# A change to a kernel

A Trainium2 kernel in raw Bass. Each change is traced through the code before it is run; then its result is given, and at the end why.

## The inputs

From the reference program:

~~~python
D_MODEL = 1024
BATCH = 1
SEQ = 2048
DEPTH = 2
CHUNK = 64
D_MIX = D_MODEL
HEAD_DIM = 64
ATT_WIDTH = D_MIX // 2
ATT_HEADS = ATT_WIDTH // HEAD_DIM
ATT_KV_HEADS = ATT_HEADS // 4
ATT_GROUP = ATT_HEADS // ATT_KV_HEADS
KV_WIDTH = ATT_KV_HEADS * HEAD_DIM
WINDOW = 128
WINDOW_CHUNKS = WINDOW // CHUNK
POOL_WIDTH = D_MIX // 4
POOL_WINDOWS = (2, 4, 8, 16)
POOL_GROUPS = len(POOL_WINDOWS)
POOL_GROUP_DIM = POOL_WIDTH // POOL_GROUPS
RET_WIDTH = D_MIX // 4
RET_HEADS = RET_WIDTH // HEAD_DIM
ROPE_BASE = 10000.0
IN_SIZES = (ATT_WIDTH, KV_WIDTH, KV_WIDTH, POOL_WIDTH, RET_WIDTH, RET_WIDTH, RET_WIDTH, RET_WIDTH)
D_IN = sum(IN_SIZES)
IN_SPLITS = [int(s) for s in np.cumsum(IN_SIZES)[:-1]]
N_EXPERTS = 32
N_EXPERT_GROUPS = 8
EXPERTS_PER_GROUP = N_EXPERTS // N_EXPERT_GROUPS
TOP_K = 2
D_EXPERT = D_MODEL // 2
EPS = 1e-6
kernel_name = "hybrid_swa_pool_retention_grouped_moe"
_drawn_inputs = setup_inputs
def setup_inputs(seed: int = 0) -> dict:
    key = jax.random.key(seed)
    ks = jax.random.split(key, 16)
    f32 = jnp.float32
    n = lambda k, shape, sc: jax.random.normal(k, shape, f32) * sc
    return {
        "x": n(ks[0], (BATCH, SEQ, D_MODEL), 1.0),
        "norm_mix": 1.0 + n(ks[1], (DEPTH, D_MODEL), 0.1),
        "w_in": n(ks[2], (DEPTH, D_MODEL, D_IN), D_MODEL ** -0.5),
        "q_norm": 1.0 + n(ks[3], (DEPTH, HEAD_DIM), 0.1),
        "k_norm": 1.0 + n(ks[4], (DEPTH, HEAD_DIM), 0.1),
        "sinks": n(ks[5], (DEPTH, ATT_HEADS), 0.5),
        "pool_w": n(ks[6], (DEPTH, POOL_GROUPS, POOL_GROUP_DIM, POOL_GROUP_DIM), POOL_GROUP_DIM ** -0.5),
        "pool_scale": 1.0 + n(ks[7], (DEPTH, POOL_WIDTH), 0.1),
        "w_out": n(ks[8], (DEPTH, D_MIX, D_MODEL), 0.5 * D_MIX ** -0.5),
        "norm_ffn": 1.0 + n(ks[9], (DEPTH, D_MODEL), 0.1),
        "router_w": n(ks[10], (D_MODEL, N_EXPERTS), D_MODEL ** -0.5),
        "router_b": n(ks[11], (N_EXPERTS,), 0.01),
        "w_gate": n(ks[12], (DEPTH, N_EXPERTS, D_MODEL, D_EXPERT), D_MODEL ** -0.5),
        "w_up": n(ks[13], (DEPTH, N_EXPERTS, D_MODEL, D_EXPERT), D_MODEL ** -0.5),
        "w_down": n(ks[14], (DEPTH, N_EXPERTS, D_EXPERT, D_MODEL), 0.5 * D_EXPERT ** -0.5),
    }
def setup_inputs(seed=0):
    import zlib
    import numpy as np
    out = dict(_drawn_inputs(seed))
    spreads = {}
    factors = {'sinks': 6.636}
    for name, (base, spread) in spreads.items():
        noise = np.random.default_rng([zlib.crc32(name.encode()), seed]).standard_normal(out[name].shape)
        drawn = base * np.exp(spread * noise) if base else spread * noise
        out[name] = __import__('jax').numpy.asarray(drawn.astype(out[name].dtype))
    for name, factor in factors.items():
        out[name] = (out[name] * factor).astype(out[name].dtype)
    return out
~~~

## The kernel

This version passes the check below. Parts that the changes do not touch are left out, as marked.

~~~python
from contextlib import ExitStack
import numpy as np
import concourse.bass as bass
from concourse import mybir
P = 128
SEQ, D, DEPTH = 2048, 1024, 2
TILES = SEQ // P
DC = D // P
DIN = 2048
HD = 64
QW, KVW, UW, RW = 512, 128, 256, 256
Q0, K0, V0 = 0, QW, QW + KVW
U0 = V0 + KVW
RQ0 = U0 + UW
RV0, RG0 = RQ0 + 2 * RW, RQ0 + 3 * RW
# ... lines 16 to 25 stand in the diff
EPS = 1e-6
BIG = 1e30
FIRST = 4096
ARENA = 25024
WINDOWS = (2, 4, 8, 16)
F32 = mybir.dt.float32
I32 = mybir.dt.int32
U32 = mybir.dt.uint32
ALU = mybir.AluOpType
ACT = mybir.ActivationFunctionType
X = mybir.AxisListType.X
CONSTS = {}
_at = 0
# ... lines 39 to 45 stand in the diff
def constant_arrays():
    c = np.zeros((P, NCONST), np.float64)
    def put(name, a):
        at, n = CONSTS[name]
        c[:, at:at + n] = np.asarray(a, np.float64).reshape(P, n)
    i, j = np.arange(P)[:, None], np.arange(P)[None, :]
    put("ident", i == j)
    put("before", i < j)
    put("ones", np.ones((P, P)))
    put("causal", i <= j)
    cur, first, prev = (np.zeros((P, 4, P)) for _ in range(3))
# ... lines 57 to 68 left out
    put("gamma", g)
    put("rev8", np.tile(8 - np.arange(8), (P, 1)))
    put("rev32", np.tile(32 - np.arange(32), (P, 1)))
    put("slot0", np.tile(STRIDE * np.arange(NE), (P, 1)))
    put("thr", np.tile(np.arange(ROUNDS), (P, 1)))
    put("keys", np.tile(32 - np.arange(32) + FIRST * 32 * (np.arange(32) == 0), (P, 1)))
    put("place32", np.tile(np.arange(32), (P, 1)))
# ... lines 76 to 88 stand in the diff
    both = lambda a: np.concatenate([a, a], 1)[:, :, None]
    per_chunk = lambda a: a.reshape(DEPTH, -1, P).transpose(0, 2, 1)
    heads = sinks.reshape(DEPTH, 2, 2, 2).transpose(0, 2, 3, 1)
    heads = np.broadcast_to(heads[:, :, None, :, :, None], (DEPTH, 2, 64, 2, 2, 2)).reshape(DEPTH, P, 8)
    maps = pool_w.reshape(DEPTH, 2, 2, 64, 64).transpose(0, 2, 3, 1, 4).reshape(DEPTH, P, P)
    router = np.broadcast_to(router_w.reshape(DC, P, NE).transpose(1, 0, 2).reshape(1, P, DC * NE), (DEPTH, P, DC * NE))
# ... lines 95 to 104 stand in the diff
        def sem(name):
            return ctx.enter_context(nc.semaphore(name))
        bank = [ctx.enter_context(nc.psum_tensor(f"bank{i}", [P, 512], F32)) for i in range(8)]
        bA, bB, bC, bD, bE, bF, bIP0, bIP1 = bank
        bIP = [bIP0, bIP1]
        cst = sb("cst", NCONST)
        def const(name, p0=0, p1=P):
            at, n = CONSTS[name]
            return cst[p0:p1, at:at + n]
        ident, before, ones, causal = (const(n) for n in ("ident", "before", "ones", "causal"))
        pool_cur = const("pool_cur").rearrange("p (g n) -> p g n", g=4)
        pool_first = const("pool_first").rearrange("p (g n) -> p g n", g=4)
        pool_prev = const("pool_prev").rearrange("p (g n) -> p g n", g=4)
        wts = sb("wts", 24576)
# ... lines 119 to 143 stand in the diff
        arena = sb("arena", ARENA)
        used = {"mix": 0, "moe": 0}
        def part(phase, n):
            at = used[phase]
            used[phase] = at + n
            assert used[phase] <= ARENA, used
            return arena[:, at:at + n]
        xf = [part("mix", D) for _ in range(2)]
        xr = [part("mix", D) for _ in range(2)]
        hn, hT = part("mix", D), part("mix", D).rearrange("p (d n) -> p d n", d=DC)
        proj = [part("mix", DIN) for _ in range(2)]
        h2n, h2T = part("mix", D), part("mix", D).rearrange("p (d n) -> p d n", d=DC)
        sq, qn, kn = part("mix", 640), part("mix", 512), part("mix", 256)
        rk = part("mix", 512)
        rtmp = part("mix", 1024).rearrange("p (n h d) -> p n h d", n=4, h=8)
        rt = [part("mix", 512).rearrange("p (n h d) -> p n h d", n=2, h=8) for _ in range(2)]
        qT = part("mix", 512).rearrange("p (g c j n) -> p g c j n", g=2, c=2, j=2)
        kTr = part("mix", 512).rearrange("p (g c r n) -> p g c r n", g=2, c=2, r=2)
        rT = part("mix", 512).rearrange("p (j n) -> p j n", j=4)
        pr = part("mix", 1024).rearrange("p (a g n) -> p a g n", a=2, g=4)
        prT = part("mix", 1024).rearrange("p (a g n) -> p a g n", a=2, g=4)
        v0w = [part("mix", 128) for _ in range(2)]
        upv = [part("mix", 256) for _ in range(2)]
        iT = part("mix", 512).rearrange("p (h n) -> p h n", h=4)
# ... lines 168 to 171 left out
        yc = part("mix", 256)
        squares = part("mix", 512).bitcast(mybir.dt.bfloat16)
        eg, sg = part("mix", 256), part("mix", 256)
        mixT = part("mix", D).rearrange("p (d n) -> p d n", d=DC)
        es, sc, bi, mb, mb2 = (part("mix", 32) for _ in range(5))
        r32, oh1, oh2, pick, slots, junk = (part("mix", 32) for _ in range(6))
        g2, g2n = part("mix", 16).rearrange("p (g k) -> p g k", g=8), part("mix", 16).rearrange("p (g k) -> p g k", g=8)
        g8 = [part("mix", 8) for _ in range(6)]
# ... lines 180 to 188 stand in the diff
        xf_full, xr_full, rt_full = ([sem(f"{n}_full{b}") for b in range(2)] for n in ("xf", "xr", "rt"))
# ... lines 190 to 196 stand in the diff
        qkT_ready, rT_ready, pe_scores = sem("qkT_ready"), sem("rT_ready"), sem("pe_scores")
        neg_max, exp_done, probs_ready = sem("neg_max"), sem("exp_done"), sem("probs_ready")
        inner_ready, pe_h2T, h2T_ready, pe_router = sem("inner_ready"), sem("pe_h2T"), sem("h2T_ready"), sem("pe_router")
        pe_ykv, kvd_read, ysq_ready, z_ready = sem("pe_ykv"), sem("kvd_read"), sem("ysq_ready"), sem("z_ready")
        exp_gate, silu_ready, yc_ready = sem("exp_gate"), sem("silu_ready"), sem("yc_ready")
        pe_pT, pT_ready, pe_lin, pool_ready = sem("pe_pT"), sem("pT_ready"), sem("pe_lin"), sem("pool_ready")
        pe_ycT, ycT_ready, pe_pv, attn_ready = sem("pe_ycT"), sem("ycT_ready"), sem("pe_pv"), sem("attn_ready")
        vw_ready = sem("vw_ready")
        pe_oproj, x_new = sem("pe_oproj"), sem("x_new")
        sumsq_2, h2n_ready = sem("sumsq_2"), sem("h2n_ready")
        exp_router, picks_ready, pe_rank = sem("exp_router"), sem("picks_ready"), sem("pe_rank")
        rank_read = sem("rank_read")
        slots_ready = sem("slots_ready")
        passed = sem("passed")
# ... lines 211 to 221 stand in the diff
            return (bC, bD, bE)[n // 3][:, (n % 3) * w:(n % 3) * w + w]
# ... lines 223 to 232 stand in the diff
        def steps(e, run):
            run(0, 0, True, False, False)
            run(1, 1, True, True, False)
# ... lines 236 to 254 left out
        def rows(t):
            return bass.ds(t * P, P)
        @block.sync
        def _(e):
# ... lines 259 to 266 stand in the diff
                    with e.If(l == 0):
                        e.dma_start(dst, x[rows(t), :]).then_inc(full, 16)
                    with e.Else():
                        e.dma_start(dst, out[rows(t), :]).then_inc(full, 16)
                def load_par():
                    e.dma_start(par[:, :], small[bass.ds(l, 1)].rearrange("o p n -> p (o n)")).then_inc(par_full, 16)
# ... lines 273 to 275 left out
                wait_alone(e, down_done, h0 * 2 + 1)
# ... lines 277 to 279 left out
                wait_alone(e, down_done, h0 * 2 + 2)
                with e.If(l > 0):
                    load_par()
                    wait_alone(e, x_adds, h0 * 2 + 1)
                    e.dma_start(xf[0], out[rows(0), :]).then_inc(xf_full[0], 16)
                def rest():
# ... lines 286 to 289 left out
                    with e.If(l == 0):
                        wait_alone(e, x_adds, 1)
                        for k in range(PADS // P):
                            e.dma_start(hrows[SEQ + k * P:SEQ + (k + 1) * P, :], h2n).then_inc(pad_rows, 16)
                            e.dma_start(out[SEQ + k * P:SEQ + (k + 1) * P, :], h2n).then_inc(pad_rows, 16)
                    e.dma_start(table.rearrange("(p n) k -> p (n k)", p=P),
                                pads_d.rearrange("(p n) k -> p (n k)", p=P)).then_inc(table_clear, 16)
                def step(s, b, front, back, tail):
                    t0 = l * TILES + s
                    if tail:
                        wait_alone(e, h2n_ready, t0 - 1)
                        e.dma_start(hrows[rows(s - 2), :], h2n).then_inc(h_stored, 16)
# ... lines 302 to 317 left out
                    if back:
                        wait_alone(e, x_new, t0 * 2)
                        e.dma_start(out[rows(s - 1), :], xr[1 - b]).then_inc(x_stored, 16)
# ... lines 321 to 329 stand in the diff
                        src = w_down[bass.ds(l, 1), bass.ds(i, 1), k * 256:(k + 1) * 256, :]
                        e.dma_start(wexp[:, b, 2, k * 2048:(k + 1) * 2048].rearrange("p (f c) -> p f c", f=2),
                                    src.rearrange("o u (f p) c -> p (o u f) c", p=P)).then_inc(w_full[2][b], 16)
                steps(e, step)
                R = read_rounds(e, l)
# ... lines 335 to 360 stand in the diff
            e.wait_ge(table_clear, DEPTH * 16)
            e.wait_ge(pad_rows, PADS // P * 32)
        @block.gpsimd
        def _(e):
            e.memset(h2n, 0.0)
            for k in range(2):
                e.memset(v0w[k], 0.0)
# ... lines 368 to 373 stand in the diff
            e.reg_mov(turns, 0)
            with e.Fori(0, DEPTH) as l:
                def step(s, b, front, back, tail):
# ... lines 377 to 383 left out
                    if tail:
                        wait_alone(e, slots_ready, t0 - 1)
                        for k in range(2):
                            e.indirect_dma_start(
                                table, bass.IndirectOffsetOnAxis(ap=sloti[b][:, k:k + 1].bitcast(U32), axis=0),
                                pay[b][:, 2 * k:2 * k + 2], None).then_inc(slots_written, 16)
                    if front:
                        wait_alone(e, proj_ready, t0 * 4 + 3)
                        wait_alone(e, rt_full[b], half_count(l, s, b))
                        src = proj[b][:, RQ0:RQ0 + 512].rearrange("p (h k d) -> p h k d", h=8, k=2)
# ... lines 394 to 415 left out
                    if tail:
                        wait_alone(e, slots_written, (t0 - 1) * 32)
                        e.nop().then_inc(slots_free, 1)
                steps(e, step)
                R = read_rounds(e, l)
                wait_alone(e, h_stored, (l + 1) * TILES * 16)
                wait_alone(e, x_stored, (l + 1) * TILES * 16)
                e.wait_ge(pad_rows, PADS // P * 32)
                with e.Fori(0, R):
# ... lines 425 to 465 stand in the diff
                    for i in (NE - 2, NE - 1):
                        add(i, i % 2, WIDTHS[i])
                    e.reg_add(halves, halves, NE // 2)
                    e.reg_add(turns, turns, 1)
        @block.scalar
        def _(e):
            halves = e.alloc_register("act_halves")
            e.reg_mov(halves, 0)
            turns = e.alloc_register("act_turns")
            e.reg_mov(turns, 0)
            a = nc.scalar.activation
            with e.Fori(0, DEPTH) as l:
# ... lines 478 to 482 left out
                def step(s, b, front, back, tail):
                    t0 = l * TILES + s
                    o = 1 - b
                    if back:
# ... lines 487 to 490 left out
                        a(kTr[:, :, :, o], bD[:, 0:256].rearrange("p (g c n) -> p g c n", g=2, c=2), ACT.Copy,
                          scale=kg).then_inc(qkT_ready, 1)
                        e.wait_ge(proj_ready, t0 * 4)
                        a(eg, proj[o][:, RG0:RG0 + RW], ACT.Exp, scale=-1.0).then_inc(exp_gate, 1)
                    if front:
# ... lines 496 to 499 left out
                        a(proj[b][:, 0:512], bIP0[:, :], ACT.Copy).then_inc(proj_ready, 1)
                    if back:
                        e.wait_ge(neg_max, t0)
                        for k in range(2):
                            for g in range(4):
                                n = 4 * k + g
                                a(pr[:, k, g], (bC, bD)[k][:, g * P:(g + 1) * P], ACT.Exp, bias=stat[:, 16 + n:17 + n],
                                  scale=1.0, accum_out=stat[:, 24 + n:25 + n])
                        a(stat[:, 40:48], stat[:, 32:40], ACT.Exp).then_inc(exp_done, 1)
                    if front:
                        e.wait_ge(proj_psum, t0 * 4 + 2)
                        a(proj[b][:, 512:1024], bIP1[:, :], ACT.Copy).then_inc(proj_ready, 1)
                    if tail:
                        e.wait_ge(pe_router, t0 - 1)
                        a(es, bA[:, 0:32], ACT.Exp, scale=-1.0).then_inc(exp_router, 1)
# ... lines 515 to 519 left out
                    if front:
                        e.wait_ge(proj_psum, t0 * 4 + 3)
                        a(proj[b][:, 1024:1536], bIP0[:, :], ACT.Copy).then_inc(proj_ready, 1)
# ... lines 523 to 531 left out
                    if front:
                        e.wait_ge(proj_psum, t0 * 4 + 4)
                        a(proj[b][:, 1536:2048], bIP1[:, :], ACT.Copy).then_inc(proj_ready, 1)
                    if back:
                        e.wait_ge(pe_pv, t0)
                        a(mixT[:, 0:4].rearrange("p j n -> p (j n)"), bF[:, :], ACT.Copy).then_inc(attn_ready, 1)
                        e.wait_ge(x_new, t0 * 2)
                        a(squares, xr[o], ACT.Square, accum_out=stat[:, 4:5]).then_inc(sumsq_2, 1)
                steps(e, step)
# ... lines 541 to 573 stand in the diff
        def _(e):
            v = nc.vector
            e.nop().then_inc(rank_read, 1)
# ... lines 577 to 585 stand in the diff
                v.tensor_scalar(val, src, 1.0 / n, EPS, ALU.mult, ALU.add)
                e.drain()
                v.tensor_scalar(t.bitcast(I32), val.bitcast(I32), 1, None, ALU.logical_shift_right)
                e.drain()
                v.tensor_scalar(y.bitcast(I32), t.bitcast(I32), -1.0, float(0x5f3759df), ALU.mult, ALU.add)
# ... lines 591 to 598 left out
            def bc(ap, shape):
                return ap.to_broadcast(shape)
# ... lines 601 to 603 left out
            e.wait_ge(consts_full, 16)
            with e.Fori(0, DEPTH) as l:
# ... lines 606 to 619 left out
                e.wait_ge(x_adds, e.snap(halves) * 2 + 1)
                hn_of(0, 0)
                def step(s, b, front, back, tail):
# ... lines 623 to 655 left out
                    if back:
# ... lines 657 to 667 left out
                        v.tensor_tensor(pr.rearrange("p a g n -> p (a g) n"), pr.rearrange("p a g n -> p (a g) n"),
                                        bc(stat[:, 24:32].unsqueeze(2), [P, 8, P]), ALU.mult).then_inc(probs_ready, 1)
# ... lines 670 to 707 left out
                    if back:
                        for k in range(2):
# ... lines 710 to 713 left out
                            v.tensor_tensor(xr[o][:, cols], xr[o][:, cols], bIP[k][:, :], ALU.add).then_inc(x_new, 1)
# ... lines 715 to 718 left out
                        if isinstance(s, int) and s == 1:
                            e.wait_ge(pad_rows, PADS // P * 32)
# ... lines 721 to 732 left out
                def route(l, s, b):
# ... lines 734 to 762 left out
                    v.tensor_tensor(pick, oh1, oh2, ALU.add).then_inc(picks_ready, 1)
# ... lines 764 to 767 left out
                    v.tensor_tensor(stat[:, 3:4], stat[:, 6:7], stat[:, 7:8], ALU.add)
# ... lines 769 to 771 left out
                def place(l, s, b):
                    t0 = l * TILES + s
                    e.wait_ge(slots_free, t0 - 1)
                    v.tensor_scalar(pay[b][:, :].bitcast(F32).rearrange("p (k c) -> p k c", k=2)[:, :, 1], stat[:, 6:8],
# ... lines 776 to 782 stand in the diff
                    v.tensor_tensor(base[:, :], bA[:, 64:96], base[:, :], ALU.add)
                    v.tensor_tensor_reduce(junk, oh1, slots, 1.0, 0.0, ALU.mult, ALU.add, slotf[:, 0:1])
                    e.drain()
# ... lines 786 to 792 stand in the diff
                e.drain()
                v.scalar_tensor_tensor(out=keys[:, :], in0=base[:, :], scalar=32.0, in1=const("keys"), op0=ALU.mult, op1=ALU.add)
                e.drain()
                v.tensor_tensor_reduce(junk, keys[:, :], ident[:, 0:32], 1.0, 0.0, ALU.mult, ALU.add, ranks[:, 0:1])
                e.drain()
                v.tensor_scalar(junk, keys[:, :], ranks[:, 0:1], None, ALU.is_gt)
# ... lines 799 to 809 left out
                v.tensor_tensor(junk, junk, const("per_width"), ALU.mult)
                e.drain()
                v.tensor_tensor(junk, junk, const("offset"), ALU.subtract)
                e.drain()
                v.tensor_reduce(count[:, 0:1], junk, X, ALU.max)
                e.drain()
                v.tensor_scalar(junk[:, 0:ROUNDS], const("thr"), count[:, 0:1], None, ALU.is_lt)
                e.drain()
                v.tensor_reduce(count[:, 1:2], junk[:, 0:ROUNDS], X, ALU.add)
                e.drain()
                v.tensor_copy(rounds[:, :], count[:, 1:2]).then_inc(rounds_ready, 1)
# ... lines 821 to 836 stand in the diff
                        v.tensor_tensor(hTm[:, 1:3], sgm[:, 1:3], bD[:, 0:3 * w].rearrange("p (k n) -> p k n", n=w)[:, 0::2],
# ... lines 838 to 859 stand in the diff
                    o = 1 - b
                    first = isinstance(s, int) and s == 1
                    def chunk(n, part=(0, DC)):
                        if not front:
                            return
                        if part[0] == 0:
# ... lines 866 to 900 left out
                    if back:
                        e.wait_ge(qkT_ready, t0)
                        for g in range(2):
                            for c in range(2):
                                for a in range(2):
                                    ph = slice(64 * a, 64 * a + 64)
                                    q = qT[ph, g, c].rearrange("p j n -> p (j n)")
                                    at = (2 * g + c) * P
                                    dst = (bC, bD)[a]
                                    if c == 0:
                                        f = kTr[ph, g].rearrange("p c r n -> p (c r) n")
                                        keys = f[:, o:4 - o:3 - 2 * o]
                                    else:
                                        keys = kTr[ph, g, :, o]
# ... lines 915 to 989 left out
                    if tail:
                        e.wait_ge(picks_ready, t0 - 1)
                        mm(bA[:, 32:64], before, pick, start=True, stop=True)
                        mm(bA[:, 64:96], ones, pick, start=True, stop=True).then_inc(pe_rank, 1)
# ... lines 994 to 1014 left out
                steps(e, step)
                e.wait_ge(keys_ready, l + 1)
                mm(bB[:, 0:64], ones, hot_keys[:, :], start=True, stop=True).then_inc(pe_order, 1)
                R = read_rounds(e, l)
                e.wait_ge(x_new, (l + 1) * TILES * 2)
# ... lines 1020 to 1073 stand in the diff
                                for d in range(4, DC):
# ... lines 1075 to 1097 stand in the diff
    from concourse.bass_utils import run_bass_kernel_spmd
    nc = bacc.Bacc("TRN2", target_bir_lowering=False, num_devices=1)
    inputs = {name: np.ascontiguousarray(a) for name, a in inputs.items()}
    arrays = {"x": inputs["x"].reshape(SEQ, D), "small": small_parameters(*(inputs[n] for n in _SMALL))}
    arrays.update((name, inputs[name]) for name in ("w_in", "w_out", "w_gate", "w_up", "w_down"))
# ... lines 1103 to 1110 left out
~~~

## The check

Each version is built for the chip and then run in the instruction-level simulator with its race detector on. The run must end, and the outputs must be finite and agree with the reference within bounds. A version can fail by a data race, a semaphore race, a deadlock, NaN or inf, wrong values, a read of memory that it has not written, or a refusal by the build. The simulator fills memory that was never written with NaN and refuses most reads of bytes that still belong to an earlier tile.

## Change 1, to the kernel above

~~~diff
--- before.py
+++ after.py
@@ -16,10 +16,12 @@
 NE, DE = 32, 512
 FC = DE // P
 NT = 168
-WIDTHS = (NT,) * 6 + (160,) * 2 + (152,) * 2 + (148,) * 3 + (140,) * 3 + (136,) * 8 + (P,) * 8
-BLOCKS = tuple(1 + (w > P) for w in WIDTHS)
-TURN_BLOCKS = sum(BLOCKS)
-LANE_BLOCKS = tuple(sum(BLOCKS[b::2]) for b in range(2))
+WIDTHS = (NT,) * 6 + (160,) * 2 + (155,) * 2 + (150,) * 3 + (140,) * 3 + (135,) * 8 + (P,) * 8
+GROUPS = tuple(-(-w // 32) for w in WIDTHS)
+TURN_GROUPS = sum(GROUPS)
+LANE_GROUPS = tuple(sum(GROUPS[b::2]) for b in range(2))
+GMAX = max(GROUPS)
+PIECE = D // 4
 ROUNDS = -(-SEQ // NT)
 STRIDE = ROUNDS * NT
 PADS = 256
@@ -39,7 +41,7 @@
 for _name, _n in (("ident", P), ("before", P), ("ones", P), ("causal", P), ("pool_cur", 4 * P),
                   ("pool_first", 4 * P), ("pool_prev", 4 * P), ("gamma", 128), ("rev8", 8),
                   ("rev32", 32), ("slot0", 32), ("thr", ROUNDS), ("token", 1), ("keys", 32), ("place32", 32),
-                  ("per_width", 32), ("offset", 32)):
+                  ("per_width", 32), ("offset", 32), ("quarter", GMAX), ("spare", 1)):
     CONSTS[_name] = (_at, _n)
     _at += _n
 NCONST = _at
@@ -76,13 +78,15 @@
     put("per_width", np.tile(1.0 / np.array(WIDTHS), (P, 1)))
     put("offset", np.tile((1.015 + FIRST * (np.arange(32) == 0)) / np.array(WIDTHS), (P, 1)))
     put("token", i)
+    put("quarter", np.tile(i // 32, (1, GMAX)))
+    put("spare", 4 * (SEQ + i % 32))
     freq = (1.0 / (10000.0 ** (np.arange(32) / 32.0)).astype(np.float32)).astype(np.float32)
     ang = (np.arange(SEQ, dtype=np.float32)[:, None] * freq[None, :]).astype(np.float64)
     at = (np.arange(SEQ) % P + 1)[:, None]
     scale = np.concatenate([gamma[None] ** at, gamma[None] ** -at * HD ** -0.5], 1)
     rot = np.stack([np.cos(ang), np.sin(ang)], 1)[:, :, None, :] * scale[:, None, :, None]
     pads = np.zeros((NE * STRIDE, 2), np.int32)
-    pads[:, 0] = SEQ + np.arange(NE * STRIDE) % PADS
+    pads[:, 0] = 4 * (SEQ + np.arange(NE * STRIDE) % PADS)
     return {"consts": c.astype(np.float32), "rot": rot.reshape(SEQ, 512).astype(np.float32),
             "pads": pads}
 def small_parameters(norm_mix, norm_ffn, q_norm, k_norm, sinks, pool_w, pool_scale, router_w, router_b):
@@ -95,10 +99,11 @@
     bias = np.broadcast_to(router_b.reshape(1, 1, NE), (DEPTH, P, NE))
     return np.ascontiguousarray(np.concatenate(
         [per_chunk(norm_mix), per_chunk(norm_ffn), both(q_norm), both(k_norm), heads, maps,
-         per_chunk(pool_scale), router, bias], 2))
+         per_chunk(pool_scale), router, bias, norm_ffn.reshape(DEPTH, P, DC)], 2))
 def program(nc, x, small, w_in, w_out, w_gate, w_up, w_down, consts_d, rot_d, pads_d, out):
     hrows = nc.dram_tensor("hrows", (SEQ + PADS, D), F32).ap()
     table = nc.dram_tensor("table", (NE * STRIDE, 2), I32).ap()
+    hpieces, opieces = (t.rearrange("t (a c) -> (t a) c", a=4) for t in (hrows, out))
     with ExitStack() as ctx:
         def sb(name, cols, dt=F32):
             return ctx.enter_context(nc.sbuf_tensor(name, [P, cols], dt))
@@ -119,25 +124,24 @@
         win = wts[:, 0:16384].rearrange("p (n d c) -> p n d c", n=4, d=DC)
         wout = wts[:, 16384:24576].rearrange("p (d c) -> p d c", d=DC)
         wexp = wts[:, :].rearrange("p (b g n) -> p b g n", b=2, g=3)
-        par = sb("par", 2 * DC + 2 + 8 + 128 + 2 + 256 + 32)
+        par = sb("par", 2 * DC + 2 + 8 + 128 + 2 + 256 + 32 + DC)
         gmix, gffn = par[:, 0:8], par[:, 8:16]
         qg, kg, sink = par[:, 16:17], par[:, 17:18], par[:, 18:26]
         pw = par[:, 26:154].rearrange("p (j e) -> p j e", j=2)
         pscale = par[:, 154:156]
         rw = par[:, 156:412].rearrange("p (d e) -> p d e", d=DC)
         rb = par[:, 412:444]
+        gffn8 = par[:, 444:452]
         qgs = sb("qgs", 1)
         base = sb("base", 32)
         count = sb("count", 4)
         rounds = sb("rounds", 1, I32)
-        tab0 = sb("tab0", 64, I32)
-        tab1 = sb("tab1", 64, I32)
+        tab = sb("tab", NE * GMAX * 2, I32)[:, :].rearrange("p (i g c) -> p i g c", i=NE, g=GMAX)
+        quarter = sb("quarter", GMAX, I32)
         keys = sb("keys", 32)
         ranks = sb("ranks", 2)
         hot_keys = sb("hot_keys", 64)
         order = sb("order", 32, I32)
-        cur = [sb(f"cur{b}", 4, I32) for b in range(2)]
-        rows_in = [sb(f"rows_in{b}", 2, I32) for b in range(2)]
         stat = sb("stat", 64)
         newton = sb("newton", 48)
         tok = sb("tok", 2)
@@ -180,9 +184,10 @@
         slotf = part("mix", 2)
         sloti = [sb(f"sloti{b}", 2, I32) for b in range(2)]
         pay = [sb(f"pay{b}", 4, I32) for b in range(2)]
-        xg = part("moe", 2 * D).rearrange("p (k d) -> p k d", k=2)
-        xT_all, sgm_all, hTm_all, yTs_all = (part("moe", n * NT) for n in (DC, FC, FC, DC))
-        ysb = part("moe", 2 * D).rearrange("p (k d) -> p k d", k=2)
+        xg, ysb = ([part("moe", GMAX * PIECE) for _ in range(2)] for _ in range(2))
+        xT_all = [part("moe", DC * NT + 32) for _ in range(2)]
+        sgm_all, hTm_all = (part("moe", FC * NT) for _ in range(2))
+        piece = part("moe", NE * GMAX).bitcast(I32).rearrange("p (i g) -> p i g", i=NE)
         consts_full, pad_rows = sem("consts_full"), sem("pad_rows")
         par_full, wout_full = sem("par_full"), sem("wout_full")
         win_full = [sem(f"win_full{n}") for n in range(4)]
@@ -190,7 +195,8 @@
         x_stored, h_stored, table_clear = sem("x_stored"), sem("h_stored"), sem("table_clear")
         w_full = [[sem(f"w_full{g}{b}") for b in range(2)] for g in range(3)]
         tab_full = [sem(f"tab_full{b}") for b in range(2)]
-        slots_written, gathered, added = sem("slots_written"), sem("gathered"), sem("added")
+        slots_written, added = sem("slots_written"), sem("added")
+        gathered = [sem(f"gathered{b}") for b in range(2)]
         sumsq_f, hn_ready, pe_hnT, hT_ready = sem("sumsq_f"), sem("hn_ready"), sem("pe_hnT"), sem("hT_ready")
         proj_psum, proj_ready = sem("proj_psum"), sem("proj_ready")
         qk_ready, rope_ready, pe_qkrT = sem("qk_ready"), sem("rope_ready"), sem("pe_qkrT")
@@ -211,11 +217,10 @@
         slots_free = sem("slots_free")
         rounds_ready, keys_ready, pe_order = sem("rounds_ready"), sem("keys_ready"), sem("pe_order")
         gu_done, down_done = sem("gu_done"), sem("down_done")
-        pe_xT, xT_read = sem("pe_xT"), sem("xT_read")
-        pe_y, y_read = sem("pe_y"), sem("y_read")
-        silu_done, hid_ready, yT_ready = sem("silu_done"), sem("hid_ready"), sem("yT_ready")
+        x_turned, xT_ready = sem("x_turned"), sem("xT_ready")
+        y_turned, y_scaled = sem("y_turned"), sem("y_scaled")
+        silu_done, hid_ready = sem("silu_done"), sem("hid_ready")
         x_adds = sem("x_adds")
-        targets_ready = sem("targets_ready")
         block = ctx.enter_context(nc.Block())
         def gu_at(f, k, w):
             n = 2 * f + k
@@ -223,10 +228,17 @@
         def at_width(tile, w):
             n = tile.shape[1] // NT
             return tile[:, 0:n * w].rearrange("p (n w) -> p n w", w=w)
-        def blocks_to(i):
-            return sum(BLOCKS[:i])
-        def lane_blocks_to(i):
-            return sum(BLOCKS[i % 2:i + 1:2])
+        def xT_at(b, w):
+            return xT_all[b][:, 0:DC * w].rearrange("p (n w) -> p n w", w=w)
+        def windows(tile, at, n, stride, w):
+            g = -(-w // 32)
+            step = w // g
+            first = tile[:, at:at + 32]
+            return bass.AP(first.tensor, first.offset, [first.ap[0], [stride, n], [step, g], [1, 32]])
+        def groups_to(i):
+            return sum(GROUPS[:i])
+        def lane_groups_to(i):
+            return sum(GROUPS[i % 2:i + 1:2])
         def wait_alone(e, s, value):
             e.wait_ge(s, value)
             e.sem_inc(passed, 1)
@@ -259,8 +271,6 @@
             e.dma_start(cst[:, :], consts_d).then_inc(consts_full, 16)
             halves = e.alloc_register("sp_halves")
             e.reg_mov(halves, 0)
-            turns = e.alloc_register("sp_turns")
-            e.reg_mov(turns, 0)
             with e.Fori(0, DEPTH) as l:
                 h0 = e.snap(halves)
                 def load_x(dst, full, t):
@@ -321,9 +331,9 @@
                 def load_weights(i, b, n=None):
                     for g in range(2):
                         for k, w in enumerate((w_gate, w_up)):
-                            src = w[bass.ds(l, 1), bass.ds(i, 1), g * 512:(g + 1) * 512, :]
+                            src = w[bass.ds(l, 1), bass.ds(i, 1), :, :].rearrange("o u (p d) f -> p (o u d) f", d=DC)
                             e.dma_start(wexp[:, b, g, k * 2048:(k + 1) * 2048].rearrange("p (d f) -> p d f", d=4),
-                                        src.rearrange("o u (d p) f -> p (o u d) f", p=P)).then_inc(w_full[g][b], 16)
+                                        src[:, 4 * g:4 * g + 4, :]).then_inc(w_full[g][b], 16)
                     if n is not None:
                         wait_alone(e, down_done, n + 1)
                     for k in range(2):
@@ -335,26 +345,25 @@
                 wait_alone(e, slots_written, (l + 1) * TILES * 32)
                 with e.Fori(0, R) as r:
                     h = e.snap(halves)
-                    turn = e.snap(turns)
                     wait_alone(e, x_adds, h * 2 + 1)
                     def expert(i, half, b, w):
                         n = h * 2 + i
                         index = i if i == 0 else e.value_load(order[0:1, i:i + 1], min_val=0, max_val=NE - 1)
                         slot = e.snap(index * STRIDE + r * w)
                         wait_alone(e, gu_done, n * 2 + 2)
-                        e.dma_start(tab0[:, 2 * i:2 * i + 2], table[bass.ds(slot, P), :]).then_inc(tab_full[b], 16)
-                        if w > P:
-                            e.dma_start(tab1[0:w - P, 2 * i:2 * i + 2], table[bass.ds(slot + P, w - P), :]).then_inc(tab_full[b], 16)
+                        g = GROUPS[i]
+                        for a in range(4):
+                            e.dma_start(tab[32 * a:32 * a + w // g, i, 0:g, :], table[bass.ds(slot, w), :].rearrange(
+                                "(g s) c -> s g c", g=g)).then_inc(tab_full[b], 16)
                         if i == 0:
                             with e.If(r > 0):
                                 wait_alone(e, down_done, n + 1)
                                 load_weights(i, b)
-                            wait_alone(e, gathered, (turn * TURN_BLOCKS + blocks_to(1)) * 16)
+                            wait_alone(e, x_turned, h * 2 + 1)
                         else:
                             load_weights(index, b, n)
                     experts(expert)
                     e.reg_add(halves, halves, NE // 2)
-                    e.reg_add(turns, turns, 1)
             wait_alone(e, x_adds, e.snap(halves) * 2 + 1)
             e.wait_ge(x_stored, DEPTH * TILES * 16)
             e.wait_ge(h_stored, DEPTH * TILES * 16)
@@ -368,6 +377,12 @@
                 e.memset(upv[k], 0.0)
             e.memset(kTr, 0.0)
             e.drain().then_inc(x_adds, 1)
+            e.wait_ge(consts_full, 16)
+            e.memset(tab, 0)
+            e.tensor_copy(quarter[:, :], const("quarter"))
+            e.drain()
+            e.tensor_copy(tab[:, :, :, 0].rearrange("p i g -> p (i g)"), const("spare").to_broadcast([P, NE * GMAX]))
+            e.drain()
             halves = e.alloc_register("pool_halves")
             e.reg_mov(halves, 0)
             turns = e.alloc_register("pool_turns")
@@ -425,41 +440,24 @@
                     h = e.snap(halves)
                     turn = e.snap(turns)
                     def gather(i, b, w):
-                        wait_alone(e, tab_full[b], (turn * LANE_BLOCKS[b] + lane_blocks_to(i)) * 16)
-                        e.tensor_copy(rows_in[b][:, 0:1], tab0[:, 2 * i:2 * i + 1])
-                        if w > P:
-                            e.tensor_copy(rows_in[b][0:w - P, 1:2], tab1[0:w - P, 2 * i:2 * i + 1])
-                        e.drain()
-                        e.indirect_dma_start(xg[:, 0, :], None, hrows, bass.IndirectOffsetOnAxis(
-                            ap=rows_in[b][:, 0:1].bitcast(U32), axis=0)).then_inc(gathered, 16)
-                        if w > P:
-                            e.indirect_dma_start(xg[0:w - P, 1, :], None, hrows, bass.IndirectOffsetOnAxis(
-                                ap=rows_in[b][0:w - P, 1:2].bitcast(U32), axis=0)).then_inc(gathered, 16)
-                    def targets(i, b, w):
-                        e.tensor_copy(cur[b][:, 0:2], tab0[:, 2 * i:2 * i + 2])
-                        if w > P:
-                            e.tensor_copy(cur[b][0:w - P, 2:4], tab1[0:w - P, 2 * i:2 * i + 2])
+                        wait_alone(e, tab_full[b], h * 64 + (i // 2 + 1) * 64)
+                        e.tensor_tensor(piece[:, i, 0:GROUPS[i]], tab[:, i, 0:GROUPS[i], 0], quarter[:, 0:GROUPS[i]], ALU.add)
+                        e.drain()
+                        if i >= 2:
+                            wait_alone(e, x_turned, h * 2 + i - 1)
+                        for g in range(GROUPS[i]):
+                            e.indirect_dma_start(xg[b][:, g * PIECE:(g + 1) * PIECE], None, hpieces, bass.IndirectOffsetOnAxis(
+                                ap=piece[:, i, g:g + 1].bitcast(U32), axis=0)).then_inc(gathered[b], 16)
                     def add(i, b, w):
-                        wait_alone(e, y_read, (h * 2 + i) * 4 + 5)
-                        e.indirect_dma_start(out, bass.IndirectOffsetOnAxis(
-                            ap=cur[b][:, 0:1].bitcast(U32), axis=0), ysb[:, 0, :], None,
-                            compute_op=ALU.add).then_inc(added, 16)
-                        if w > P:
-                            e.indirect_dma_start(out, bass.IndirectOffsetOnAxis(
-                                ap=cur[b][0:w - P, 2:3].bitcast(U32), axis=0), ysb[0:w - P, 1, :], None,
+                        for g in range(GROUPS[i]):
+                            wait_alone(e, y_scaled, turn * TURN_GROUPS + groups_to(i) + g + 1)
+                            e.indirect_dma_start(opieces, bass.IndirectOffsetOnAxis(
+                                ap=piece[:, i, g:g + 1].bitcast(U32), axis=0), ysb[b][:, g * PIECE:(g + 1) * PIECE], None,
                                 compute_op=ALU.add).then_inc(added, 16)
-                        wait_alone(e, added, (turn * TURN_BLOCKS + blocks_to(i + 1)) * 16)
-                        if i + 2 < NE:
-                            targets(i + 2, b, WIDTHS[i + 2])
-                        e.drain().then_inc(x_adds, 1)
+                        wait_alone(e, added, (turn * TURN_GROUPS + groups_to(i + 1)) * 16)
+                        e.nop().then_inc(x_adds, 1)
                     def expert(i, half, b, w):
-                        if i >= 1:
-                            wait_alone(e, pe_xT, (h * 2 + i) * 4)
                         gather(i, b, w)
-                        if i < 2:
-                            targets(i, b, w)
-                        if i == 1:
-                            e.drain().then_inc(targets_ready, 1)
                         if i >= 2:
                             add(i - 2, b, WIDTHS[i - 2])
                     experts(expert)
@@ -541,33 +539,24 @@
                 R = read_rounds(e, l)
                 with e.Fori(0, R):
                     h = e.snap(halves)
-                    def y_out(n, b, w):
-                        e.wait_ge(x_adds, n)
-                        for k in range(2 if w == P else 4):
-                            e.wait_ge(pe_y, (n - 1) * 4 + (2 * k + 2 if w == P else k + 1))
-                            m = P if k < 2 else w - P
-                            a(ysb[0:m, k // 2, (k % 2) * 512:(k % 2) * 512 + 512], (bA, bB)[k % 2][0:m, :],
-                              ACT.Copy, scale=cur[b][0:m, 1 + 2 * (k // 2):2 + 2 * (k // 2)].bitcast(F32)).then_inc(
-                                  y_read, 2 if w == P else 1)
+                    turn = e.snap(turns)
+                    def y_scale(i, b):
+                        e.wait_ge(y_turned, h * 2 + i + 2)
+                        for g in range(GROUPS[i]):
+                            y = ysb[b][:, g * PIECE:(g + 1) * PIECE]
+                            a(y, y, ACT.Copy, scale=tab[:, i, g, 1:2].bitcast(F32)).then_inc(y_scaled, 1)
                     def expert(i, half, b, w):
                         n = h * 2 + i
-                        sgm, yTs = at_width(sgm_all, w), at_width(yTs_all, w)
-                        if i == 0:
-                            e.wait_ge(targets_ready, e.snap(turns) + 1)
-                        else:
-                            y_out(n, 1 - b, WIDTHS[i - 1])
+                        sgm = at_width(sgm_all, w)
+                        if i > 0:
+                            y_scale(i - 1, 1 - b)
                         e.wait_ge(gu_done, n * 2 + 5)
                         a(sgm[:, 0:2], bC[:, 0:3 * w].rearrange("p (k n) -> p k n", n=w)[:, 0::2], ACT.Silu).then_inc(silu_done, 1)
                         a(sgm[:, 2], gu_at(2, 0, w), ACT.Silu).then_inc(silu_done, 1)
                         e.wait_ge(gu_done, n * 2 + 6)
                         a(sgm[:, 3], gu_at(3, 0, w), ACT.Silu).then_inc(silu_done, 1)
-                        e.wait_ge(down_done, n + 3)
-                        for k, bk in enumerate((bF, bIP0, bIP1)):
-                            m = 3 if k < 2 else 2
-                            a(yTs[:, 3 * k:3 * k + m].rearrange("p d n -> p (d n)"), bk[:, 0:m * w], ACT.Copy)
-                        e.drain().then_inc(yT_ready, 1)
                     experts(expert)
-                    y_out(h * 2 + NE, 1, WIDTHS[-1])
+                    y_scale(NE - 1, 1)
                     e.reg_add(halves, halves, NE // 2)
                     e.reg_add(turns, turns, 1)
         @block.vector
@@ -577,9 +566,11 @@
             e.nop().then_inc(slots_free, 2)
             e.nop().then_inc(gu_done, 4)
             e.nop().then_inc(down_done, 2)
-            e.nop().then_inc(y_read, 1)
+            e.nop().then_inc(y_turned, 1)
             halves = e.alloc_register("dve_halves")
             e.reg_mov(halves, 0)
+            turns = e.alloc_register("dve_turns")
+            e.reg_mov(turns, 0)
             def rstd(dst, src, n):
                 w = dst.shape[1]
                 val, y, t = newton[:, 0:w], newton[:, 16:16 + w], newton[:, 32:32 + w]
@@ -776,7 +767,7 @@
                                     stat[:, 3:4], None, ALU.mult)
                     v.tensor_copy(pay[b][:, :].rearrange("p (k c) -> p k c", k=2)[:, :, 0], tok[:, :])
                     e.drain()
-                    v.tensor_scalar(tok[:, :], tok[:, :], float(P), None, ALU.add)
+                    v.tensor_scalar(tok[:, :], tok[:, :], float(4 * P), None, ALU.add)
                     e.wait_ge(pe_rank, t0 - 1)
                     v.tensor_tensor(slots, bA[:, 32:64], base[:, :], ALU.add)
                     e.drain()
@@ -786,7 +777,7 @@
                     v.tensor_tensor_reduce(junk, oh2, slots, 1.0, 0.0, ALU.mult, ALU.add, slotf[:, 1:2])
                     e.drain().then_inc(rank_read, 1)
                     v.tensor_copy(sloti[b][:, :], slotf).then_inc(slots_ready, 1)
-                v.tensor_copy(tok[:, :], bc(const("token"), [P, 2]))
+                v.tensor_scalar(tok[:, :], bc(const("token"), [P, 2]), 4.0, None, ALU.mult)
                 e.drain()
                 steps(e, step)
                 v.tensor_tensor(base[:, :], base[:, :], const("slot0"), ALU.subtract)
@@ -821,16 +812,37 @@
                 R = read_rounds(e, l)
                 with e.Fori(0, R):
                     h = e.snap(halves)
-                    def x_in(n, w):
-                        xT = at_width(xT_all, w)
-                        for k in range(4):
-                            e.wait_ge(pe_xT, n * 4 + k + 1)
-                            v.tensor_tensor(xT[:, 2 * k:2 * k + 2], (bA, bB)[k % 2][:, 0:2 * w].rearrange("p (d n) -> p d n", d=2),
-                                            bc(gffn[:, 2 * k:2 * k + 2].unsqueeze(2), [P, 2, w]), ALU.mult).then_inc(xT_read, 1)
-                    x_in(h * 2, WIDTHS[0])
+                    turn = e.snap(turns)
+                    def x_in(i, n, b, w):
+                        xT = xT_at(b, w)
+                        e.wait_ge(gathered[b], (turn * LANE_GROUPS[b] + lane_groups_to(i)) * 16)
+                        if i >= 2:
+                            e.wait_ge(gu_done, n * 2 + 2)
+                        step = w // GROUPS[i]
+                        for g in range(GROUPS[i]):
+                            x_piece = xg[b][:, g * PIECE:(g + 1) * PIECE].rearrange("p (r d) -> p d r", d=DC)
+                            v.transpose(windows(xT_all[b], g * step, DC, w, 32), x_piece)
+                            e.drain()
+                        e.nop().then_inc(x_turned, 1)
+                        v.tensor_tensor(xT, xT, bc(gffn8.unsqueeze(2), [P, DC, w]), ALU.mult).then_inc(xT_ready, 1)
+                    def y_turn(i, n, b, w):
+                        e.wait_ge(down_done, n + 3)
+                        if i >= 2:
+                            e.wait_ge(x_adds, n)
+                        g = GROUPS[i]
+                        for k, bk in enumerate((bF, bIP0, bIP1)):
+                            m = 3 if k < 2 else 2
+                            y = ysb[b][:, 0:g * PIECE].rearrange("p (g r d) -> p d g r", g=g, d=DC)
+                            v.transpose(y[:, 3 * k:3 * k + m], windows(bk, 0, m, w, w))
+                        e.drain().then_inc(y_turned, 1)
+                    x_in(0, h * 2, 0, WIDTHS[0])
                     def expert(i, half, b, w):
                         n = h * 2 + i
                         sgm, hTm = at_width(sgm_all, w), at_width(hTm_all, w)
+                        if i >= 1:
+                            y_turn(i - 1, n - 1, 1 - b, WIDTHS[i - 1])
+                        if i < NE - 1:
+                            x_in(i + 1, n + 1, 1 - b, WIDTHS[i + 1])
                         e.wait_ge(silu_done, n * 3 + 1)
                         v.tensor_tensor(hTm[:, 0], sgm[:, 0], gu_at(0, 1, w), ALU.mult).then_inc(hid_ready, 1)
                         e.wait_ge(silu_done, n * 3 + 2)
@@ -838,22 +850,20 @@
                                         ALU.mult).then_inc(hid_ready, 1)
                         e.wait_ge(silu_done, n * 3 + 3)
                         v.tensor_tensor(hTm[:, 3], sgm[:, 3], gu_at(3, 1, w), ALU.mult).then_inc(hid_ready, 1)
-                        if i < NE - 1:
-                            x_in(n + 1, WIDTHS[i + 1])
                     experts(expert)
+                    y_turn(NE - 1, h * 2 + NE - 1, 1, WIDTHS[-1])
                     e.reg_add(halves, halves, NE // 2)
+                    e.reg_add(turns, turns, 1)
         @block.tensor
         def _(e):
             halves = e.alloc_register("pe_halves")
             e.reg_mov(halves, 0)
-            turns = e.alloc_register("pe_turns")
-            e.reg_mov(turns, 0)
             mm = nc.tensor.matmul
             def tr(dst, src, m=P):
                 return nc.tensor.transpose(dst, src, ident[0:m, 0:m])
             e.wait_ge(consts_full, 16)
             with e.Fori(0, DEPTH) as l:
-                e.wait_ge(y_read, e.snap(halves) * 8 + 1)
+                e.wait_ge(y_turned, e.snap(halves) * 2 + 1)
                 e.wait_ge(par_full, (l + 1) * 16)
                 def step(s, b, front, back, tail):
                     t0 = l * TILES + s
@@ -1020,54 +1030,20 @@
                 wait_alone(e, rank_read, (l + 1) * TILES + 1)
                 with e.Fori(0, R):
                     h = e.snap(halves)
-                    turn = e.snap(turns)
-                    def x_in(i, n, w, ks=range(4)):
-                        if ks[0] == 0:
-                            e.wait_ge(gathered, (turn * TURN_BLOCKS + blocks_to(i + 1)) * 16)
-                        for k in ks:
-                            if k < 2 and i >= 2:
-                                e.wait_ge(y_read, (n - 1) * 4 + k)
-                            if k >= 2:
-                                e.wait_ge(xT_read, n * 4 + k - 1)
-                            for j in range(2):
-                                d = 2 * k + j
-                                at = (bA, bB)[k % 2][:, j * w:j * w + w]
-                                last = tr(at[:, 0:P], xg[:, 0, d * P:(d + 1) * P])
-                                if w > P:
-                                    last = tr(at[:, P:w], xg[0:w - P, 1, d * P:(d + 1) * P], w - P)
-                            last.then_inc(pe_xT, 1)
-                    def y_out(n, w, ks=range(4)):
-                        yTs = at_width(yTs_all, w)
-                        if ks[0] == 0:
-                            e.wait_ge(yT_ready, n)
-                        for k in ks:
-                            if k >= 2 and w == P:
-                                continue
-                            if k >= 2:
-                                wait_alone(e, y_read, (n - 1) * 4 + k)
-                            m0, m = (0, P) if k < 2 else (P, w - P)
-                            for j in range(4):
-                                d = 4 * (k % 2) + j
-                                i = tr((bA, bB)[k % 2][0:m, j * P:(j + 1) * P], yTs[:, d, m0:m0 + m])
-                            i.then_inc(pe_y, 2 if w == P else 1)
                     def hidden(b, f, k, d, w):
-                        xT = at_width(xT_all, w)
+                        xT = xT_at(b, w)
                         lhs = wexp[:, b, d // 4, k * 2048 + d % 4 * 512 + f * P:k * 2048 + d % 4 * 512 + f * P + P]
                         start = d == 0 and k == 0 and f != 1
                         return mm(gu_at(f, k, w), lhs, xT[:, d, 0:w], start=start, stop=(d == DC - 1), skip_group_check=True)
-                    e.wait_ge(y_read, h * 8 + 1)
-                    x_in(0, h * 2, WIDTHS[0])
                     def expert(i, half, b, w):
                         n = h * 2 + i
                         hTm = at_width(hTm_all, w)
-                        e.wait_ge(xT_read, n * 4 + 4)
+                        e.wait_ge(xT_ready, n + 1)
                         wait_alone(e, w_full[0][b], (h + half + 1) * 32)
                         for d in range(4):
                             for k in range(2):
                                 for f in range(FC):
                                     hidden(b, f, k, d, w)
-                            if i > 0 and d >= 1:
-                                y_out(n, WIDTHS[i - 1], ((0, 1), (2,), (3,))[d - 1])
                         wait_alone(e, w_full[1][b], (h + half + 1) * 32)
                         for f in range(FC):
                             for k in range(2):
@@ -1075,23 +1051,18 @@
                                     j = hidden(b, f, k, d, w)
                             if f >= 2:
                                 j.then_inc(gu_done, 1)
-                        if i < NE - 1:
-                            x_in(i + 1, n + 1, WIDTHS[i + 1], (0, 1))
+                        e.wait_ge(y_turned, n + 1)
                         wait_alone(e, w_full[2][b], (h + half + 1) * 32)
                         for f in range(FC):
                             if f != 2:
                                 wait_alone(e, hid_ready, n * 3 + (1, 2, 2, 3)[f])
                             for d in range(DC):
-                                lhs = wexp[:, b, 2, f * D + d * P:f * D + d * P + P]
+                                lhs = wexp[:, b, 2, f * D:f * D + D].rearrange("p (m d) -> p d m", d=DC)[:, d]
                                 dst = (bF, bIP0, bIP1)[d // 3][:, (d % 3) * w:(d % 3) * w + w]
                                 j = mm(dst, lhs, hTm[:, f, 0:w], start=(f == 0 and d % 3 == 0), stop=(f == FC - 1), skip_group_check=True)
-                            if f < 2 and i < NE - 1:
-                                x_in(i + 1, n + 1, WIDTHS[i + 1], (f + 2,))
                         j.then_inc(down_done, 1)
                     experts(expert)
-                    y_out(h * 2 + NE, WIDTHS[-1])
                     e.reg_add(halves, halves, NE // 2)
-                    e.reg_add(turns, turns, 1)
 _SMALL = ["norm_mix", "norm_ffn", "q_norm", "k_norm", "sinks", "pool_w", "pool_scale", "router_w", "router_b"]
 def kernel(**inputs):
     import concourse.bacc as bacc
~~~

### Trace

1. Diff in order, no judgement.
 - Widths become 168x6, 160x2, 155x2, 150x3, 140x3, 135x8, 128x8. `GROUPS` is ceil(w/32), that is 6, 5, 5, 5, 5, 5, 4, and `PIECE`=256.
 - New constants are `quarter` and `spare`. Table pads and `tok` count quarter rows (times 4).
 - `par` gains `gffn8`. `hpieces` and `opieces` view rows in quarters.
 - `tab` and `quarter` replace `tab0`, `tab1`, `cur` and `rows_in`.
 - The moe arena is laid out anew: two each of `xg`, `ysb`, `xT_all`, and a `piece` array.
 - Semaphores `x_turned`, `xT_ready`, `y_turned`, `y_scaled` and `gathered[b]` replace the PE transpose set.
 - SP loads four copies of the table slice, and gate/up rows as `(p d)`.
 - Pool gathers and adds per group. Scalar scales `ysb`. Vector transposes x and y. PE loses its transposes.

2. Space. In bytes: `wts` 98304, `arena` 100096, `cst` 2397*4=9588, `par` 452*4=1808, `tab` 1536, and the small tensors (with `quarter`, `sloti`, `pay`) 1200. The sum is 212532, against about 208 KiB, the usable size the Trainium skill's SBUF page gives. Rounding each tensor up to 32 bytes adds about 236 and still fits. The moe part uses 6144+2752+1344+192=10432 columns of 25024.

3. First writes of new names. `tab` and `quarter` are written by Pool after `consts_full`, with drains. SP writes `tab` only after `slots_written`, which Pool's later DMAs raise. `gffn8` arrives with `par`. `piece` starts at moe column 10240, which is `h2n`; the `h_stored` and `pad_rows` waits on Pool, and the table wait on all slots, come before its first write. Closed.

4. Gather indices. For w=168, g=6 the slice `tab[32*a:32*a+28, i, 0:6]` puts slot 28g+s at partition 32a+s. Adding quarter a to 4*token gives the piece row. Rows s=28..31 keep `spare`, 4*(SEQ+28..31), with weight 0 from the memset. All widths divide: 155/5=31, 150/5=30, 140/5=28, 135/5=27.

5. Feature order. Partition 32a+s of `xg` holds features 256a+8r+d. A 32x32 block transpose of `p d r` gives partition 32a+r, column s, block d, so feature (32a+r)*8+d. This agrees with the gate/up view `(p d)`, with `norm_ffn.reshape(DEPTH, P, DC)`, and with `w_down` columns `(m d)`. Closed.

6. Do the waits cycle? Expert 0: SP raises `tab_full` to 64; Pool waits h*64+64 and gathers six pieces; Vector waits `gathered[0]` at 96, then raises `x_turned` and `xT_ready`; PE waits `xT_ready` 1. Its `y_turned` wait of 1 is met by the initial nop.
 Middle expert 5: Pool's gather waits `x_turned` 4, meaning x_in(3), which Vector ran in expert 2. Pool then runs add(3), needing y_scale(3), which Scalar runs in expert 4 after `y_turned` 5 = y_turn(3). Vector's y_turn(4) waits `down_done` 7 = 2+5 and `x_adds` 4 = 1+3 adds (0..2), freeing `ysb[0]`. x_in(6) waits gather(6), which follows add(3) only and needs x_in(4) turned.
 Last: y_turn(31), y_scale(31) and the adds of 30 and 31 drain the pipeline, with the loop's later lines adding NE-2 and NE-1. No cycle. Per round the counts rise 64 per lane item, 32 in `x_turned`, and `TURN_GROUPS` in `y_scaled`, matching the wait formulas.

7. Buffer reuse across engines. `xT_all[b]` is rewritten after `gu_done` n*2+2, which is expert n-2's gate/up (initial 4). `hTm` is rewritten after y_turn(i-1) waited for the previous down. `sgm` is rewritten after y_scale(i-1), which follows the earlier hidden products on Vector. bF, bIP0 and bIP1 are rewritten after `y_turned` n+1. Each reader is covered, so no bank conflict is seen.

8. The y windows. Is a read past the written columns harmful? For w=168 and m=3 the last window starts at 2*168+140=476 and ends at 508, inside 512. For m=2 in bIP1 it reads columns 336..339, which earlier projections wrote. The extra rows s=28..31 are scaled by 0 and go to spare rows. This side only reads the overlap, so results survive.

9. The x windows write the overlap. Lines: `for g in range(GROUPS[i]):` and `v.transpose(windows(xT_all[b], g * step, DC, w, 32), x_piece)`. Inside `windows` w is 32, so each instruction writes 32 columns at g*step in each of 8 blocks, stride w=168.
 - g=0 writes 0..31 of each block, g=1 writes 28..59, replacing the four junk columns. This continues in ascending order, so interior overlaps are repaired.
 - g=5 starts at 140 and writes 140..171 of block d. Columns 168..171 are block d+1's columns 0..3.
 Is anything written there afterwards? g=0 filled those columns first, and the `e.drain()` after each transpose fixes this order. No later transpose follows g=5. The next line, `v.tensor_tensor(xT, xT, ...)`, only scales. So for d=1..7, slots 0..3 lose their token's features. The spare 32 columns of `xT_all` absorb only block 7's spill.

10. What lands there? The junk is rows 28..31 of group 5, gathered from hrows pad rows, zeros written from the memset `h2n`. So slots 0..3 see zero in seven of eight feature blocks, finite. For w=155 the last window is 124..155, spilling one column; for 150 two; for 140 four; for 135 (step 27, start 108) five. Widths 160 and 128 do not spill. The table fills an expert's slots from rank 0, so those slots hold real tokens: 6*4+2*1+3*2+3*4+8*5=84 slots in the first round of each layer. Their expert outputs enter `out` with true weights, and layer 2 carries the errors on.

11. Forecast. Waits and space close, and the remaining concern, pad rows meeting spare rows in one add, involves zero addends only. The spill in step 9 happens on every schedule, raises no error, and gives finite wrong activations for many tokens. The run should end and disagree with the reference.

Verdict before the run: it gives wrong values (chance of passing: 6 in 100).

### Result

The version failed with a data race.

~~~text
RaceCondition: Single-core race (core 0)
READ(out) without proper synchronization with prior op WRITE(out) that updates added to 16, but this READ only waited on added >= 0. Both are SDMA packets (numbered per (queue, engine) ring, over the whole run, in the order their producers registered them): prior is packet #50 on SWDGE queue 0 (qPoolDynamic) engine 7; current is packet #51 on SWDGE queue 0 (qPoolDynamic) engine 7: same ring (engine 7), but no packet from #50 up to (not including) #51 carries DMB, and a bit on the later packet itself orders nothing before it. Remedy: DMB on the earlier packet (or one between them) if the produc [cut]
Prior Instruction I-2540 :  PL DMACopy out=[dt.float32@out_set:[[256, 9216], [1, 256]]] in=[dt.float32@arena_set+3072:[[25024, 128], [1, 256]], dt.uint32@arena_set+10240:[[25024, 128], [1, 1]], R[Pool_last_index_2538]] queue=qPoolDynamic mode=Copy oob_is_err=True cce_op=AluOpType.add single_packet=False ant_dge_precooked=False  update:S[added]+=16
Current Instruction I-2547 :  PL DMACopy out=[dt.float32@out_set:[[256, 9216], [1, 256]]] in=[dt.float32@arena_set+3328:[[25024, 128], [1, 256]], dt.uint32@arena_set+10241:[[25024, 128], [1, 1]], R[Pool_last_index_2545]] queue=qPoolDynamic mode=Copy oob_is_err=True cce_op=AluOpType.add single_packet=False ant_dge_precooked=False  update:S[added]+=16
~~~

## Trying a fix

The message, cut near its end, sets `I-2540` against `I-2547`: accumulates of `ysb[0]` groups 0 and 1 (arena 3072, 3328) through `piece[:, 0, 0]` and `piece[:, 0, 1]`. `add` waits on `added` only after all groups, so their destinations must differ. For w=168, partitions with s=28..31 keep `put("spare", 4 * (SEQ + i % 32))`, identical in every group; engine 7 fits partitions 28..31. Step 11 dismissed meetings as zero addends, but each accumulate reads `out`. Pads modulo 256 can meet spares too. Supply disjoint rows: pads modulo 224, spares 224+5g+max(s-27,0). Waiting between groups would leave duplicates inside one DMA. Separately, step 9's spill is hidden behind this race; block stride w+32-step removes it, and 8*172=1376 columns fit `DC * NT + 32`.

~~~diff
--- before.py
+++ after.py
@@ -42,5 +42,5 @@
                   ("pool_first", 4 * P), ("pool_prev", 4 * P), ("gamma", 128), ("rev8", 8),
                   ("rev32", 32), ("slot0", 32), ("thr", ROUNDS), ("token", 1), ("keys", 32), ("place32", 32),
-                  ("per_width", 32), ("offset", 32), ("quarter", GMAX), ("spare", 1)):
+                  ("per_width", 32), ("offset", 32), ("quarter", GMAX), ("spare", GMAX)):
     CONSTS[_name] = (_at, _n)
     _at += _n
@@ -80,5 +80,5 @@
     put("token", i)
     put("quarter", np.tile(i // 32, (1, GMAX)))
-    put("spare", 4 * (SEQ + i % 32))
+    put("spare", 4 * (SEQ + PADS - 32 + 5 * np.arange(GMAX)[None, :] + np.maximum(i % 32 - 27, 0)))
     freq = (1.0 / (10000.0 ** (np.arange(32) / 32.0)).astype(np.float32)).astype(np.float32)
     ang = (np.arange(SEQ, dtype=np.float32)[:, None] * freq[None, :]).astype(np.float64)
@@ -87,5 +87,5 @@
     rot = np.stack([np.cos(ang), np.sin(ang)], 1)[:, :, None, :] * scale[:, None, :, None]
     pads = np.zeros((NE * STRIDE, 2), np.int32)
-    pads[:, 0] = 4 * (SEQ + np.arange(NE * STRIDE) % PADS)
+    pads[:, 0] = 4 * (SEQ + np.arange(NE * STRIDE) % (PADS - 32))
     return {"consts": c.astype(np.float32), "rot": rot.reshape(SEQ, 512).astype(np.float32),
             "pads": pads}
@@ -230,5 +230,6 @@
             return tile[:, 0:n * w].rearrange("p (n w) -> p n w", w=w)
         def xT_at(b, w):
-            return xT_all[b][:, 0:DC * w].rearrange("p (n w) -> p n w", w=w)
+            pitch = w + 32 - w // -(-w // 32)
+            return xT_all[b][:, 0:DC * pitch].rearrange("p (n w) -> p n w", w=pitch)[:, :, 0:w]
         def windows(tile, at, n, stride, w):
             g = -(-w // 32)
@@ -382,5 +383,5 @@
             e.tensor_copy(quarter[:, :], const("quarter"))
             e.drain()
-            e.tensor_copy(tab[:, :, :, 0].rearrange("p i g -> p (i g)"), const("spare").to_broadcast([P, NE * GMAX]))
+            e.tensor_copy(tab[:, :, :, 0], const("spare").unsqueeze(1).to_broadcast([P, NE, GMAX]))
             e.drain()
             halves = e.alloc_register("pool_halves")
@@ -822,5 +823,5 @@
                         for g in range(GROUPS[i]):
                             x_piece = xg[b][:, g * PIECE:(g + 1) * PIECE].rearrange("p (r d) -> p d r", d=DC)
-                            v.transpose(windows(xT_all[b], g * step, DC, w, 32), x_piece)
+                            v.transpose(windows(xT_all[b], g * step, DC, w + 32 - step, 32), x_piece)
                             e.drain()
                         e.nop().then_inc(x_turned, 1)
~~~

Every expert's at most 168 consecutive pad slots stay distinct modulo 224, and its spare rows occupy 224..253, so no two pieces of one expert share bytes; the last `added` wait still separates experts. The constants grow by five columns, 20 bytes, inside the trace's margin. The last x window now ends at its block's end, so real slots survive. The three-dimensional broadcast copy and the strided `xT` view are the new risks, besides faults that the race hid. Chance of passing: 82 in 100.

The patched version passed the check.

The pass confirms that groups with disjoint `out` rows may stay unordered, and that the patched layout gives correct outputs; it was not run on a chip. The destination hunks cure the race without a further wait, and every group's add is kept. They give up 32 of the 256 pad rows to spares. A wait between the groups would have ordered the reported pair; duplicates inside one DMA would remain only where a pad row meets a spare row in the same group. The pitch hunks, never tested apart from the others, also remove step 9's spill; no run showed that spill's own effect.

## Why change 1 failed

An accumulate reads its destination. Within one ring a later packet's read is not ordered after an earlier packet's write; the Trainium skill's DMA page asks for the earlier DMA's semaphore. Formerly `cur[b]` gave each expert distinct rows.

Second rule: a padded window that is written needs room inside its block, unless the columns that it overruns are written again before they are read.

A chip would lose nothing from the racing zero addends, but would compute wrong values from the spill.

The trace in hindsight. Step 4 recorded that s=28..31 keep `spare`, but never asked whether different groups hold the same indices. Step 6 counted `y_scaled` and `x_adds` and left out `added`, whose wait stands after the loop in `add`. Step 8 sent the extra rows to spare rows and closed on values. Step 11 weighed only pad rows against spare rows and set that aside as "zero addends only", though a race check judges addresses and order, not values. The one-column `("spare", 1)` broadcast over `NE * GMAX` showed the collision.

Step 9's spill is a separate fault by the code's arithmetic: for w=168 the last window ends at 172 with blocks 168 apart, and the 84 slots recount correctly. The failing run stopped at the race, and the patched version removes both faults, so its effect on the outputs was never shown. The forecast of wrong values named a real fault, but not the one that the check met first.

To carry over. When accumulating scatters are issued with no completion wait between them, compare the destination indices of all of them, including filler rows. Zero weights keep values right only where every addend to the shared address is zero, since a zero accumulate can still write back an old value over another's sum; and they do not make two unordered accumulates to one address acceptable to the race check.
